# A change to a kernel

A Trainium2 kernel in raw Bass. Each change is traced through the code before it is run; then its result is given, and at the end why.

## The inputs

From the reference program:

~~~python
D_MODEL = 1024
BATCH = 1
SEQ = 512
DEPTH = 2
DEC_BATCH = 8
DEC_SEQ = 8
PAST_LEN = 256
PAGE_SIZE = 128
EPS = 1e-6
DN_HEADS = 4
DN_HEAD_DIM = 128
DN_WIDTH = DN_HEADS * DN_HEAD_DIM
CONV_WIDTH = 4
DN_CHUNK = 64
SWA_GROUPS = ((128, 1), (512, 4), (2048, 16))
N_SWA_GROUPS = len(SWA_GROUPS)
SWA_HEADS = 4
SWA_HEAD_DIM = 64
SWA_WIDTH = N_SWA_GROUPS * SWA_HEADS * SWA_HEAD_DIM
SWA_OUT = SWA_HEADS * SWA_HEAD_DIM
SWA_BLOCK = 128
ROPE_THETA = 10000.0
POOL_WINDOWS = (2, 4, 8, 16)
N_POOL_GROUPS = len(POOL_WINDOWS)
POOL_GROUP = 384
POOL_WIDTH = N_POOL_GROUPS * POOL_GROUP
POOL_BUF = max(POOL_WINDOWS) - 1
N_BRANCH = 3
IN_SIZES = (3 * DN_WIDTH, DN_WIDTH, DN_HEADS, DN_HEADS, 3 * SWA_WIDTH, POOL_WIDTH, N_BRANCH * D_MODEL)
IN_COLS = sum(IN_SIZES)
PEER_KEYS = 128
PEER_EXPERTS = PEER_KEYS * PEER_KEYS
PEER_HEADS = 8
PEER_TOPK = 16
PEER_DKEY = 256
PEER_BLOCK = 128
kernel_name = "hybrid_deltanet_dilated_pool_peer_step"
~~~

The reference program's inputs, by name, type and shape:

~~~text
x_prompt: float32 [1, 512, 1024]
x_sample: float32 [8, 8, 1024]
state_delta: float32 [2, 8, 4, 128, 128]
state_conv: float32 [2, 8, 3, 1536]
cache_win0: float32 [2, 8, 128, 2, 4, 64]
cache_win1: float32 [2, 8, 256, 2, 4, 64]
cache_win2: float32 [2, 8, 256, 2, 4, 64]
state_pool: float32 [2, 8, 15, 1536]
norm_mix: float32 [2, 1024]
w_in: float32 [2, 1024, 8968]
conv_w: float32 [2, 4, 1536]
a_log: float32 [2, 4]
dt_bias: float32 [2, 4]
dn_norm: float32 [2, 128]
w_pool: float32 [2, 4, 384, 384]
pool_scale: float32 [2, 1536]
w_branch: float32 [2, 2304, 1024]
w_out: float32 [2, 1024, 1024]
norm_ffn: float32 [2, 1024]
peer_query: float32 [2, 1024, 2048]
peer_subkeys: float32 [2, 2, 128, 128]
peer_up: float32 [2, 16384, 1024]
peer_down: float32 [2, 16384, 1024]
norm_final: float32 [1024]
~~~

## The kernel

This version passes the check below. Parts that the changes do not touch are left out, as marked.

~~~python
import math
import numpy as np
from contextlib import ExitStack
import concourse.bass as bass
from concourse import mybir
F32 = mybir.dt.float32
U32 = mybir.dt.uint32
ALU = mybir.AluOpType
ACT = mybir.ActivationFunctionType
AX = mybir.AxisListType
D = 1024
DEPTH = 2
SEQ, NB, NT = 512, 8, 8
PAST = 256
EPS = 1e-6
H, HD = 4, 128
QKV = 3 * H * HD
CONV = 4
GROUPS = ((128, 1), (512, 4), (2048, 16))
SLOTS, SD = 4, 64
SW = len(GROUPS) * SLOTS * SD
POOLS = (2, 4, 8, 16)
PG = 384
PW = len(POOLS) * PG
PBUF = max(POOLS) - 1
C_Z, C_AB, C_B = QKV, QKV + 512, QKV + 512 + 2 * H
C_U = C_B + 3 * SW
C_G = C_U + PW
IN_COLS = C_G + 3 * D
KEYS, PH, TOPK = 128, 8, 16
EXPERTS = KEYS * KEYS
NQ = PH * 2
P = 128
TILES = 5
KT = D // P
NS = NB * NT
TOK = SEQ + NS
HALF = TOK // 2
ROWS = [P, P, P, P, NS]
LEVELS = 7
_names = {}
def fresh(name):
    _names[name] = _names.get(name, 0) + 1
    return f"{name}_{_names[name]}"
# ... lines 45 to 47 left out
CONST = {}
# ... lines 49 to 52 left out
    CONST[_name] = (_at, _n)
# ... lines 54 to 56 left out
def constants():
# ... lines 58 to 74 left out
    for _, dil in GROUPS[1:]:
# ... lines 76 to 81 left out
    for _, dil in GROUPS[1:]:
        seg.append((PAST + t - np.arange(PAST)[None]) % dil == 0)
    for _, dil in GROUPS:
# ... lines 85 to 91 left out
    cnt = [1.0 / np.minimum(float(w), np.arange(16) + 1.0) for w in POOLS]
    put("count", np.tile(np.stack(cnt)[None], (P, 1, 1)))
# ... lines 94 to 97 left out
class Semaphores:
    def __init__(self, make, keep):
        self.loaded = make("loaded")
        self.loaded2 = make("loaded2")
        self.loaded3 = make("loaded3")
        self.map0 = make("map0")
        self.map1 = make("map1")
# ... lines 105 to 113 stand in the diff
        self.link_pool = make("link_pool")
        self.pe_a = make("pe_a")
        self.pe_b = make("pe_b")
        self.pe_c = make("pe_c")
        self.pe_d = make("pe_d")
        self.pe_e = make("pe_e")
        self.act_a = make("act_a")
        self.act_b = make("act_b")
        self.act_c = make("act_c")
        self.act_d = make("act_d")
        self.act_e = make("act_e")
        self.dve_a = make("dve_a")
        self.dve_b = make("dve_b")
        self.dve_c = make("dve_c")
        self.dve_d = make("dve_d")
        self.dve_e = make("dve_e")
        self.pool_a = make("pool_a")
# ... lines 131 to 133 left out
        self.filled = make("filled")
# ... lines 135 to 144 left out
        self.gate_in = make("gate_in")
# ... lines 146 to 162 left out
        self.normed = make("normed")
        self.turned = make("turned")
        self.out_done = make("out_done")
        self.st_scaled = make("st_scaled")
# ... lines 167 to 172 stand in the diff
        self.gate_stored = [keep(f"gate_stored{i}") for i in range(GATE_OUT)]
# ... lines 174 to 179 stand in the diff
    def __call__(self, ins):
        ins.then_inc(self.sem, 1)
        self.n += 1
        self.eng.wait_ge(self.sem, self.base + self.n)
def bc(ap, dim, n):
    v = ap.unsqueeze(dim)
    shape = list(v.shape)
    shape[dim] = n
    return v.broadcast_to(shape)
def table(g, name, rows=P):
    o, n = CONST[name]
    return g.consts[0:rows, o:o + n]
def ident(g, rows=P):
    return table(g, "ident", rows)[:, 0:rows]
def layer(ap, l):
    names = " ".join(f"d{i}" for i in range(len(ap.shape) - 1))
    first = names.split(" ")[0]
    return ap[bass.ds(l, 1)].rearrange(f"a {names} -> (a {first}) {names[len(first) + 1:]}")
def clear_semaphores(nc, g):
    with nc.Block() as block:
        @block.gpsimd
# ... lines 201 to 211 stand in the diff
                sp.dma_start(gam[:], gamma.broadcast_to([P, D])).then_inc(s.loaded, 16)
                for to, src in sources:
                    sp.dma_start(to, src).then_inc(s.loaded3, 16)
                if sources:
                    sp.wait_ge(s.loaded3, 16 * len(sources))
# ... lines 217 to 271 left out
        last = nc.tensor.matmul(part_b(g, u), weights(k), rhs(k)[:, HALF:TOK], start=k == 0, stop=k == nk - 1)
    last.then_inc(done, 1)
def part_a(g, u):
    return g.ps[:, u % BANKS_A, 0:HALF]
def part_b(g, u):
    return g.ps[:, BANKS_A + u % BANKS_B, 0:HALF]
def part_b_prompt(g, u):
    return part_b(g, u)[:, 0:SEQ - HALF]
def part_b_samples(g, u):
    return part_b(g, u)[:, SEQ - HALF:HALF].rearrange("p (b j) -> p b j", b=NB)
def load_slabs(sp, g, ring, sources, ahead=0):
    slab = (g.s.slab0, g.s.slab1)
    for i, src in enumerate(sources):
# ... lines 285 to 290 left out
def slab_ready(eng, g, i, ahead=0):
    if i >= ahead:
        eng.wait_ge((g.s.slab0, g.s.slab1)[i % 2], 16 * ((i - ahead) // 2 + 1))
def slab_view(ring, i, nk, w):
    return ring[:, i % 2, 0:nk * w].rearrange("p (k c) -> p k c", k=nk)
def rows_of(w):
    return w.rearrange("(k p) c -> p k c", p=P)
# ... lines 298 to 320 stand in the diff
    wab = sb("wab", [P, KT, 8])
    ext, tail = sb("ext", [P, 12, EXT]), sb("tail", [P, 12, 27])
    vrows, old, new = sb("vrows", [61, P]), sb("old", [24, QKV]), sb("new", [27, QKV])
    sq, rn = sb("sq", [P, 4, TOK]), sb("rn", [P, NORMED, TOK])
    ones = g.ones
    samples = ext[:, :, EXT_S:EXT].rearrange("p c (b j) -> p c b j", b=NB)
# ... lines 327 to 376 left out
        def _(pool):
            nc.gpsimd.memset(ext[:, :, 0:CONV - 1], 0.0).then_inc(s.filled, 1)
            nc.gpsimd.memset(ab[:], 0.0).then_inc(s.filled, 1)
# ... lines 380 to 481 left out
    qT = lambda n, h: cc[:, h, cols(n)]
# ... lines 483 to 488 left out
    bank = lambda b, r, w: g.ps[0:r, b, 0:H * w].rearrange("p (h c) -> p h c", h=H)
    depth = [LEVELS, LEVELS, LEVELS, LEVELS, 3]
    steps = [[(n, k - 1 - n) for n in reversed(range(TILES)) if 0 <= k - 1 - n < depth[n]] for k in range(TILES + LEVELS)]
    units = [unit for step in steps for unit in step]
# ... lines 493 to 716 left out
    sq, rn, junk = kbg[:, 2, 0:H * NS], kbg[:, 3, 0:H * NS], kbg[:, 3, H * NS:H * NS + HD]
# ... lines 718 to 925 left out
            def means(n):
                dve.wait_ge(s.squared, n + 1)
                link(nc.vector.tensor_scalar(mean[:, n], mean[:, n], 1.0 / HD, EPS, ALU.mult, ALU.add))
                nc.vector.reciprocal(mean[:, n], mean[:, n]).then_inc(s.mean_in, 1)
# ... lines 930 to 984 left out
GATE_UNITS = 3 * KT
GATE_RING = 3
GATE_OUT = 2
class Gates:
    def __init__(self, nc, g, t, l, sb):
        self.nc, self.g, self.l = nc, g, l
        self.w = rows_of(layer(t["w_in"], l))
        self.rows = layer(t["gate_rows"], l)
        self.ring, self.out = sb("gate_ring", [P, GATE_RING, KT, P]), sb("gate_out", [P, GATE_OUT, TOK])
    def load(self, eng, i):
        j, b = divmod(i, 3)
        c = C_G + b * D + j * P
        eng.dma_start(self.ring[:, i % GATE_RING], self.w[:, :, c:c + P]).then_inc(self.g.s.gate_weights[i % GATE_RING], 16)
# ... lines 998 to 1002 left out
    def project(self, pe, v):
        nc, g, s = self.nc, self.g, self.g.s
        i, at = v // 2, v % 2 * HALF
# ... lines 1006 to 1013 left out
    def copy(self, act, v):
        g, s = self.g, self.g.s
        i, at = v // 2, v % 2 * HALF
        if v % 2 == 0 and (self.l or i >= GATE_OUT):
# ... lines 1018 to 1042 stand in the diff
    s = g.s
    ring = sb("ring", [P, 2, KT * WB])
    qk = sb("qk", [P, TILES, 2 * SW])
    tmp = sb("tmp", [P, 2, 4 * 24 * 32])
# ... lines 1047 to 1052 left out
    def store_rows(eng, kv, done):
        count = 0
        for i in range(3):
            src = lambda n: (qk[0:ROWS[n], n, SW + i * 256:SW + (i + 1) * 256], value(n)[:, i * 256:(i + 1) * 256])[kv]
# ... lines 1057 to 1067 left out
        def _(sp):
            load_slabs(sp, g, ring, [rows_of(w_in)[:, :, C_B + i * WB:C_B + (i + 1) * WB] for i in range(6)])
            sp.wait_ge(s.dve_a, 2 * TILES)
            sp.wait_ge(s.stored, store_rows(sp, 0, s.stored))
# ... lines 1072 to 1147 left out
def window_prompt(nc, g, l, vals, qkT, gates, sb):
    s = g.s
    sc, pT = sb("sc", [P, 2, 1280]), sb("pT", [P, 2, 10, P])
    stat = sb("stat", [P, 2, 4])
    units = [(n, h) for n in range(4) for h in range(SLOTS)]
    qT = lambda n, i, h: qkT[(h % 2) * SD:(h % 2 + 1) * SD, 2 * i + h // 2, cols(n)]
    kTt = lambda m0, m1, i, h: qkT[(h % 2) * SD:(h % 2 + 1) * SD, 6 + 2 * i + h // 2, m0 * P:m1 * P]
    def segments(n):
        out, at = [], 0
# ... lines 1157 to 1163 left out
    with nc.Block() as block:
        @block.gpsimd
        def _(pool):
            for i in range(len(units)):
                gates.store(pool, i)
            pool.wait_ge(s.values_stored, (l + 1) * VALUE_STORES)
# ... lines 1170 to 1233 left out
        def _(dve):
# ... lines 1235 to 1255 left out
            for u in range(len(units)):
# ... lines 1257 to 1259 left out
                dve.wait_ge(s.act_a, u + 1)
                link(nc.vector.reciprocal(stat[:, u % 2, 3:4], stat[:, u % 2, 2:3]))
                nc.vector.tensor_scalar(sc[:, u % 2, 0:w], sc[:, u % 2, 0:w], stat[:, u % 2, 3:4], None, ALU.mult).then_inc(s.dve_b, 1)
                if u:
# ... lines 1264 to 1270 stand in the diff
    apart = sb("apart", [P, 6, NB, 2, NT])
    sT = sb("sT", [P, 20, NS])
    sc, pT, stat = sb("sc", [NS, 2, 832]), sb("pT", [P, 2, 8, NS]), sb("stat", [NS, 2, 4])
# ... lines 1274 to 1280 left out
    with nc.Block() as block:
        @block.gpsimd
        def _(pool):
            for i in range(done, GATE_UNITS):
                gates.store(pool, i)
            for i in range(GATE_OUT):
                pool.wait_ge(s.gate_stored[i], 16 * (l + 1) * (GATE_UNITS // GATE_OUT))
        @block.sync
        def _(sp):
            for b in range(NB):
                if b >= RING:
                    sp.wait_ge(s.act_a, 3 * (b - RING + 1))
                for i, (j0, j1) in enumerate(((0, 1), (1, 3), (3, 5))):
                    sp.dma_start(kc[:, b % RING, j0:j1], caches[i][b, 0:(j1 - j0) * P, 0].rearrange("(m p) c -> p m c", p=P)
# ... lines 1295 to 1300 stand in the diff
                pe.wait_ge(key_rows[b % RING], 48 * (b // RING + 1))
                for q in range(3):
                    if b:
                        pe.wait_ge(s.act_a, 3 * (b - 1) + q + 1)
# ... lines 1305 to 1396 left out
        def _(dve):
# ... lines 1398 to 1418 left out
            for h in range(SLOTS):
# ... lines 1420 to 1423 left out
                nc.vector.tensor_scalar(sc[:, h % 2], sc[:, h % 2], stat[:, h % 2, 3:4], None, ALU.mult).then_inc(s.dve_d, 1)
                dve.wait_ge(s.pe_e, h + 1)
                r = (h % 2) * SD
                nc.vector.tensor_copy(g.ob[r:r + SD, h // 2, SEQ:TOK], g.ps[r:r + SD, 1 + h % 2, 0:NS]).then_inc(s.dve_c, 1)
# ... lines 1428 to 1605 stand in the diff
                pe.wait_ge(s.loaded, 16)
                pe.wait_ge(s.dve_b, KT)
                for u in range(8):
# ... lines 1609 to 1616 left out
                for k in range(KT):
                    for i in range(2):
                        last = nc.tensor.matmul(g.ps[i * NS:(i + 1) * NS, 4, :], merged[:, k, cols(4)], w_out[:, k, i * 512:(i + 1) * 512],
                                                start=k == 0, stop=k == KT - 1)
                last.then_inc(s.pe_b, 1)
# ... lines 1622 to 1636 stand in the diff
                    dve.wait_ge(s.dve_a, u + 1)
                    if b:
                        link(nc.vector.tensor_tensor(merged[:, j, :], merged[:, j, :], term[:], ALU.add))
# ... lines 1640 to 1654 left out
        parts, at = [], 0
        for shape in ((KT, TOK), (3, KT, P), (2, P), (2, P)):
# ... lines 1657 to 1661 left out
        self.hT, self.ring, self.keys, self.keysT = parts
class Router:
    def __init__(self, nc, g, sb, sc, sc0, ids, gates):
        self.nc, self.g, self.sc, self.sc0, self.ids, self.gates = nc, g, sc, sc0, ids, gates
        self.top, self.at = sb("top", [P, 2, TOPK]), sb("at", [P, 2, TOPK], U32)
# ... lines 1667 to 1707 left out
        gt = self.gates[self.chosen(n, h)]
        if i >= 2:
            act.wait_ge(s.gate_ready, i - 1)
        self.nc.scalar.activation(gt, gt, ACT.Exp, accum_out=self.den[0:r, i % 2, 0:1]).then_inc(s.gate_exp, 1)
    def normalise(self, dve, link, n, h):
        v, s, r, i = self.nc.vector, self.g.s, ROWS[n], n * PH + h
        gt = self.gates[self.chosen(n, h)]
# ... lines 1715 to 1717 left out
GROUP = 2
DIAGS = 8
CHOICES = PH * TOPK
# ... lines 1721 to 1723 left out
STEP = TOPK // GROUP
EARLY, LATE = 8, 4
PLACES = EARLY + LATE
EXTENDED = 13 * EARLY
Q_RING = 3
# ... lines 1729 to 1735 left out
TURN = [PLACE[:q].count(PLACE[q]) for q in range(PAIRS)]
def score_expert_stage(nc, g, t, l, rows, sc, sc0, ids, gates, router, late, w_q, sb):
    s = g.s
# ... lines 1739 to 1745 stand in the diff
    unit_ring = (s.slab0, s.slab1, s.map0)
    heads = [(n, h) for n in range(TILES) for h in range(PH)]
    slots = {}
# ... lines 1749 to 1924 left out
def build(nc, t, o):
    with ExitStack() as ctx:
        g = State()
        sb = lambda name, shape, dt=F32: ctx.enter_context(nc.sbuf_tensor(fresh(name), shape, dt))
        numbers = []
        def keep(name):
            return ctx.enter_context(nc.semaphore(name))
        def make(name):
            sem = keep(name)
            numbers.append(sem.num)
            return sem
        g.s = Semaphores(make, keep)
        numbers.sort()
        g.runs, first = [], numbers[0]
        for a, b in zip(numbers, numbers[1:] + [None]):
            if b != a + 1:
                g.runs.append((first, a))
                first = b
        s = g.s
# ... lines 1944 to 1949 stand in the diff
            def _(sp):
                sp.dma_start(g.consts[:], t["consts"]).then_inc(s.loaded, 16)
                sp.dma_start(g.x[:, 0:4, :], t["x_prompt"][0].rearrange("(n p) d -> p n d", p=P)).then_inc(s.loaded, 16)
                sp.dma_start(g.x[0:NS, 4, :], t["x_sample"].rearrange("b t d -> (b t) d")).then_inc(s.loaded, 16)
                sp.wait_ge(s.loaded, 48)
            @block.gpsimd
            def _(pool):
                nc.gpsimd.memset(g.ones[:], 1.0).then_inc(s.filled, 1)
                nc.gpsimd.memset(g.before[:], 0.0).then_inc(s.filled, 1)
# ... lines 1959 to 1986 stand in the diff
                    sp.dma_start(o["y_p"][0].rearrange("(n p) d -> p n d", p=P), rows[:, 0:4, :]).then_inc(s.stored, 16)
                    sp.dma_start(o["y_s"].rearrange("b t d -> (b t) d"), rows[0:NS, 4, :]).then_inc(s.stored, 16)
                    sp.wait_ge(s.stored, 32)
# ... lines 1990 to 1993 left out
def win(i, prompt):
    rows = min(GROUPS[i][0], SEQ if prompt else PAST + NT)
# ... lines 1996 to 2010 left out
    t["gate_rows"] = nc.dram_tensor("gate_rows", (DEPTH, GATE_UNITS, P, TOK), F32, kind="Internal").ap()
# ... lines 2012 to 2015 left out
~~~

## The check

Each version is built for the chip and then run in the instruction-level simulator with its race detector on. The run must end, and the outputs must be finite and agree with the reference within bounds. A version can fail by a data race, a semaphore race, a deadlock, NaN or inf, wrong values, a read of memory that it has not written, or a refusal by the build. The simulator fills memory that was never written with NaN and refuses most reads of bytes that still belong to an earlier tile. The race detector takes semaphore waits and drains, with what follows from them, as order. Queue order serves between TensorE's matmuls and transposes, except in the row-tile case below; on another engine it does not order a compute instruction's write after an earlier compute instruction's read, whatever the distance. It also counts as data races, when nothing orders them, two engines on one PSUM bank and 32-partition quadrant, reads included; two matmuls from different row tiles of one tiling mode into one bank and quadrant; and two Pool instructions in which different Q7 cores both read or both write the same 16 partitions, the cores being counted from each operand's start partition. A wait on an engine's compute instruction covers its earlier compute instructions. Most reads of SBUF or PSUM bytes last written under another tensor's name are refused, padding included.

## Change 1, to the kernel above

~~~diff
--- before.py
+++ after.py
@@ -105,9 +105,6 @@
         self.slab0 = make("slab0")
         self.slab1 = make("slab1")
         self.slab_free = make("slab_free")
-        self.gate_rows_in0 = make("gate_rows_in0")
-        self.gate_rows_in1 = make("gate_rows_in1")
-        self.gate_rows_in2 = make("gate_rows_in2")
         self.stored = make("stored")
         self.link_act = make("link_act")
         self.link_dve = make("link_dve")
@@ -167,6 +164,8 @@
         self.ab_read = make("ab_read")
         self.banks_read = make("banks_read")
         self.stored2 = keep("stored2")
+        self.pool_slab = keep("pool_slab")
+        self.merge_in = [keep(f"merge_in{i}") for i in range(MERGE_RING)]
         self.gate_weights = [keep(f"gate_weights{i}") for i in range(GATE_RING)]
         self.gate_sum = keep("gate_sum")
         self.gate_copied = keep("gate_copied")
@@ -174,6 +173,18 @@
         self.pair = [keep(f"pair{i}") for i in range(PLACES)]
 class State:
     pass
+AT_MIX, AT_LATE, AT_WORK = 0, 8192, 16384
+AT_OC = AT_WORK + 16384
+class Room:
+    def __init__(self, nc, at, end):
+        self.nc, self.at, self.end = nc, at, end
+    def __call__(self, name, shape, dt=F32):
+        at = self.at
+        self.at += -(-4 * math.prod(shape[1:]) // 32) * 32
+        assert self.at <= self.end, (name, self.at - self.end)
+        return self.nc.alloc_sbuf_tensor_at(fresh(name), shape, dt, offset=at)
+    def above(self):
+        return Room(self.nc, self.at, self.end)
 class Link:
     def __init__(self, eng, sem):
         self.eng, self.sem, self.n, self.base = eng, sem, 0, 0
@@ -201,11 +212,10 @@
         def _(pool):
             for first, last in g.runs:
                 pool.sem_clear(range(first, last + 1))
-def norm_stage(nc, g, gamma, rows, transposed=True, sources=()):
+def norm_stage(nc, g, gamma, rows, sb, transposed=True, sources=()):
     s = g.s
-    with ExitStack() as ctx:
-        sb = lambda name, shape: ctx.enter_context(nc.sbuf_tensor(fresh(name), shape, F32))
-        gam, junk, ss = sb("gam", [P, D]), sb("junk", [P, D]), sb("ss", [P, 8])
+    gam, junk, ss = sb("gam", [P, D]), sb("junk", [P, D]), sb("ss", [P, 8])
+    if True:
         with nc.Block() as block:
             @block.sync
             def _(sp):
@@ -298,23 +308,20 @@
 EXT = CONV - 1 + SEQ + NB * (CONV - 1 + NT)
 EXT_S = CONV - 1 + SEQ
 def delta_stage(nc, g, t, o, l):
-    s = g.s
     w_in = layer(t["w_in"], l)
-    with ExitStack() as ctx:
-        sb = lambda name, shape, dt=F32, c=ctx: c.enter_context(nc.sbuf_tensor(fresh(name), shape, dt))
-        zT, cc = sb("zT", [P, 4, TOK]), sb("cc", [P, 12, TOK])
-        vecs, ab = sb("vecs", [P, 64]), sb("ab", [P, TILES, 8])
-        heads, gb = sb("heads", [P, 8]), sb("gb", [P, TILES, 8])
-        with ExitStack() as inner:
-            ring = sb("ring", [P, 2, 4096], F32, inner)
-            slabs = [rows_of(w_in)[:, :, i * 512:(i + 1) * 512] for i in range(4)]
-            with ExitStack() as first:
-                norm_stage(nc, g, t["norm_mix"][bass.ds(l, 1)], sb("rows", [P, TILES, D], F32, first),
-                           sources=[(slab_view(ring, i, KT, 512), slabs[i]) for i in range(2)])
-            delta_in(nc, g, t, o, l, w_in, zT, cc, vecs, ab, heads, ring, slabs, lambda n, sh: sb(n, sh, F32, inner))
-        clear_semaphores(nc, g)
-        with ExitStack() as inner:
-            delta_chunks(nc, g, t, o, l, zT, cc, vecs, ab, heads, gb, lambda n, sh: sb(n, sh, F32, inner))
+    sb = g.space(AT_LATE)
+    zT, cc = sb("zT", [P, 4, TOK]), sb("cc", [P, 12, TOK])
+    vecs, ab = sb("vecs", [P, 64]), sb("ab", [P, TILES, 8])
+    heads, gb = sb("heads", [P, 8]), sb("gb", [P, TILES, 8])
+    inner, chunks = sb.above(), sb.above()
+    ring = inner("ring", [P, 2, 4096])
+    slabs = [rows_of(w_in)[:, :, i * 512:(i + 1) * 512] for i in range(4)]
+    first = inner.above()
+    norm_stage(nc, g, t["norm_mix"][bass.ds(l, 1)], first("rows", [P, TILES, D]), first,
+               sources=[(slab_view(ring, i, KT, 512), slabs[i]) for i in range(2)])
+    delta_in(nc, g, t, o, l, w_in, zT, cc, vecs, ab, heads, ring, slabs, inner)
+    clear_semaphores(nc, g)
+    delta_chunks(nc, g, t, o, l, zT, cc, vecs, ab, heads, gb, chunks)
 NORMED = 2 * H
 def delta_in(nc, g, t, o, l, w_in, zT, cc, vecs, ab, heads, ring, slabs, sb):
     s = g.s
@@ -1018,25 +1025,20 @@
             act.wait_ge(s.gate_stored[i % GATE_OUT], 16 * (self.l * (GATE_UNITS // GATE_OUT) + i // GATE_OUT))
         act.wait_ge(s.gate_sum, self.l * 2 * GATE_UNITS + v + 1)
         self.nc.scalar.copy(self.out[:, i % GATE_OUT, at:at + HALF], g.ps[:, 7, 0:HALF]).then_inc(s.gate_copied, 1)
-def window_stage(nc, g, t, o, l):
-    s = g.s
+def window_stage(nc, g, t, o, l, slots):
     w_in = layer(t["w_in"], l)
-    with ExitStack() as ctx:
-        sb = lambda name, shape, c=ctx: c.enter_context(nc.sbuf_tensor(fresh(name), shape, F32))
-        vals_s, qkT_s = sb("vals_s", [P, SW]), sb("qkT_s", [P, 12, NS])
-        gates = Gates(nc, g, t, l, sb)
-        with ExitStack() as prompt:
-            vals = sb("vals", [P, 4, SW], prompt)
-            qkT = sb("qkT", [P, 12, SEQ], prompt)
-            with ExitStack() as inner:
-                window_in(nc, g, t, o, l, w_in, vals, vals_s, qkT, qkT_s, gates, lambda n, sh: sb(n, sh, inner))
-            clear_semaphores(nc, g)
-            with ExitStack() as inner:
-                window_prompt(nc, g, l, vals, qkT, gates, lambda n, sh: sb(n, sh, inner))
-            clear_semaphores(nc, g)
-        with ExitStack() as inner:
-            window_samples(nc, g, t, l, vals_s, qkT_s, gates, lambda n, sh: sb(n, sh, inner))
-        clear_semaphores(nc, g)
+    late, sb = g.space(AT_LATE), g.space(AT_WORK)
+    qkT = late("qkT", [P, 12, SEQ])
+    vals_s, qkT_s = late("vals_s", [P, SW]), late("qkT_s", [P, 12, NS])
+    gates = Gates(nc, g, t, l, sb)
+    samples = sb.above()
+    vals = sb("vals", [P, 4, SW])
+    window_in(nc, g, t, o, l, w_in, vals, vals_s, qkT, qkT_s, gates, sb.above())
+    clear_semaphores(nc, g)
+    window_prompt(nc, g, l, vals, qkT, gates, sb.above())
+    clear_semaphores(nc, g)
+    window_samples(nc, g, t, l, vals_s, qkT_s, gates, samples, slots)
+    clear_semaphores(nc, g)
 WB = 384
 VALUE_STORES = 16 * 12
 def window_in(nc, g, t, o, l, w_in, vals, vals_s, qkT, qkT_s, gates, sb):
@@ -1264,7 +1266,7 @@
                     last(u - 1)
             last(len(units) - 1)
 RING = 4
-def window_samples(nc, g, t, l, vals_s, qkT_s, gates, sb):
+def window_samples(nc, g, t, l, vals_s, qkT_s, gates, sb, slots):
     s = g.s
     kc, vc = sb("kc", [P, RING, 5, 256]), sb("vc", [P, NB, 5, 256])
     kTc = sb("kTc", [P, 2, 10, P])
@@ -1295,6 +1297,7 @@
                                  ).then_inc(key_rows[b % RING], 16)
             for j, (i, m) in enumerate(tiles):
                 sp.dma_start(vc[:, :, j], caches[i][:, m * P:(m + 1) * P, 1].rearrange("b p c -> p b c")).then_inc(s.loaded2, 16)
+            sp.dma_start(pool_slab(slots, 0), pool_weights(t, l, 0)).then_inc(s.pool_slab, 16)
         @block.tensor
         def _(pe):
             def keys(b):
@@ -1428,178 +1431,253 @@
 UP = PBUF + SEQ
 US = PBUF + NT
 UW = UP + NB * US
-def pool_stage(nc, g, t, o, l, oc):
+POOL_UNITS = PW // P
+POOL_ORDER = list(reversed(range(POOL_UNITS)))
+POOL_SLABS = POOL_UNITS // 4
+SLOT = 4096
+def pool_weights(t, l, i):
+    c = C_U + (POOL_SLABS - 1 - i) * 512
+    return rows_of(layer(t["w_in"], l))[:, :, c:c + 512]
+def pool_slab(slots, i):
+    return slots[i % 2][:].rearrange("p (k c) -> p k c", k=KT)
+def pool_stage(nc, g, t, o, l, oc, slots, merge):
     s = g.s
-    w_in = layer(t["w_in"], l)
-    with ExitStack() as ctx:
-        sb = lambda name, shape: ctx.enter_context(nc.sbuf_tensor(fresh(name), shape, F32))
-        ring, wp = sb("ring", [P, 2, 4096]), sb("wp", [P, 2, 3, PG])
-        ext, sums, spare = sb("ext", [P, 2, 3, UW]), sb("sums", [P, 3, UW]), sb("spare", [P, 3, UW])
-        diff = sb("diff", [P, 2, 3, TOK])
-        old, tail = sb("old", [NB * PBUF, PW]), sb("tail", [P, 3, PBUF + NS])
-        new = sb("new", [PBUF + NS, PW])
-        smp = lambda i, c: ext[:, i, c, UP:UW].rearrange("p (b j) -> p b j", b=NB)
-        pool_p, pool_s = layer(o["pool_p"], l), layer(o["pool_s"], l)
-        G = len(POOLS)
+    sb, high = g.space(AT_WORK), g.space(AT_OC + PW // P * TOK)
+    wp, ext = sb("wp", [P, 2, 3, PG]), sb("ext", [P, 2, 3, UW])
+    sums, spare = sb("sums", [P, 2, UW]), sb("spare", [P, 2, UW])
+    diff = sb("diff", [P, 2, 3, TOK])
+    tail = sb("tail", [P, 2, 3, PBUF + NS])
+    new, old = high("new", [PBUF + NS, PW]), high("old", [NB * PBUF, PW])
+    smp = lambda i, c: ext[:, i, c, UP:UW].rearrange("p (b j) -> p b j", b=NB)
+    pool_p, pool_s = layer(o["pool_p"], l), layer(o["pool_s"], l)
+    G = len(POOLS)
+    maps_in = (s.map0, s.map1)
+    group = lambda k: G - 1 - k
+    unit = lambda p: divmod(POOL_ORDER[p], 3)
+    bank_a = lambda p: g.ps[:, p % 2, 0:HALF]
+    bank_b = lambda p: g.ps[:, 2 + p % 2, 0:HALF]
+    map_bank = lambda m: g.ps[:, 4 + m % 3, 0:HALF]
+    with nc.Block() as block:
+        @block.sync
+        def _(sp):
+            sp.dma_start(old[:], layer(t["state_pool"], l).rearrange("b j c -> (b j) c")).then_inc(s.loaded, 16)
+            sp.dma_start(pool_slab(slots, 1), pool_weights(t, l, 1)).then_inc(s.slab0, 16)
+            for k in range(2):
+                sp.dma_start(wp[:, k], rows_of(layer(t["w_pool"], l)[group(k)])).then_inc(maps_in[k], 16)
+            sp.dma_start(pool_s[:, 0:PBUF - NT], layer(t["state_pool"], l)[:, NT:PBUF]).then_inc(s.stored, 16)
+            sp.wait_ge(s.slab_free, 1)
+            sp.dma_start(pool_slab(slots, 2), pool_weights(t, l, 2)).then_inc(s.slab1, 16)
+            sp.wait_ge(s.pe_d, 6)
+            sp.dma_start(wp[:, 0], rows_of(layer(t["w_pool"], l)[group(2)])).then_inc(maps_in[0], 16)
+            sp.wait_ge(s.slab_free, 2)
+            merge.load(sp, 0)
+            sp.wait_ge(s.pe_d, 12)
+            sp.dma_start(wp[:, 1], rows_of(layer(t["w_pool"], l)[group(3)])).then_inc(maps_in[1], 16)
+            sp.wait_ge(s.slab_free, 3)
+            merge.load(sp, 1)
+            merge.load(sp, 2)
+            sp.wait_ge(s.act_c, G)
+            sp.dma_start(pool_p[0], new[0:PBUF]).then_inc(s.stored, 16)
+            for b in range(NB):
+                sp.dma_start(pool_s[b, PBUF - NT:], new[PBUF + b * NT:PBUF + (b + 1) * NT]).then_inc(s.stored, 16)
+            sp.wait_ge(s.stored, 16 * (2 + NB))
+        @block.gpsimd
+        def _(pool):
+            for i in range(2):
+                nc.gpsimd.memset(ext[:, i, :, 0:PBUF], 0.0).then_inc(s.filled, 1)
+            pool.wait_ge(s.filled, 2)
+            for k in range(G):
+                i = k % 2
+                pool.wait_ge(s.dve_a, 6 * k + 6)
+                if k >= 2:
+                    pool.wait_ge(s.pe_c, k - 1)
+                nc.gpsimd.tensor_copy(tail[:, i, :, 0:PBUF], ext[:, i, :, UP - PBUF:UP]).then_inc(s.pool_a, 1)
+                nc.gpsimd.tensor_copy(tail[:, i, :, PBUF:].rearrange("p c (b j) -> p c b j", b=NB),
+                                      ext[:, i, :, UP:UW].rearrange("p c (b j) -> p c b j", b=NB)[:, :, :, PBUF:]).then_inc(s.pool_a, 1)
+        @block.tensor
+        def _(pe):
+            def old_rows(k):
+                gi = group(k)
+                if k:
+                    pe.wait_ge(s.act_c, k - 1)
+                else:
+                    pe.wait_ge(s.loaded, 16)
+                for c in range(3):
+                    last = nc.tensor.transpose(g.ps[:, 7, c * 120:(c + 1) * 120], old[:, (3 * gi + c) * P:(3 * gi + c + 1) * P],
+                                               ident(g, 120))
+                last.then_inc(s.pe_b, 1)
+            def tails(k):
+                pe.wait_ge(s.pool_a, 2 * k + 2)
+                pe.wait_ge(s.dve_b, min(k + 2, G))
+                for c in range(3):
+                    last = nc.tensor.transpose(g.ps[0:PBUF + NS, 7, c * P:(c + 1) * P], tail[:, k % 2, c, :], ident(g))
+                last.then_inc(s.pe_c, 1)
+            def maps(k):
+                pe.wait_ge(maps_in[k % 2], 16 * (k // 2 + 1))
+                pe.wait_ge(s.dve_c, 3 * k + 3)
+                for c in range(3):
+                    for a in range(2):
+                        m = 6 * k + 2 * c + a
+                        if m >= 3:
+                            pe.wait_ge(s.act_d, m - 2)
+                        for i in range(3):
+                            last = nc.tensor.matmul(map_bank(m), wp[:, k % 2, i, c * P:(c + 1) * P],
+                                                    diff[:, k % 2, i, a * HALF:(a + 1) * HALF], start=i == 0, stop=i == 2)
+                        last.then_inc(s.pe_d, 1)
+            def raw(p):
+                u = POOL_ORDER[p]
+                w = pool_slab(slots, p // 4)
+                if p == 0:
+                    pe.wait_ge(s.pool_slab, 16 * (l + 1))
+                elif p % 4 == 0:
+                    pe.wait_ge((s.slab1, s.slab0)[p // 4 % 2], 16)
+                if p >= 2:
+                    pe.wait_ge(s.act_a, p - 1)
+                    pe.wait_ge(s.dve_a, 2 * (p - 1))
+                for k in range(KT):
+                    weights = w[:, k, (u % 4) * P:(u % 4 + 1) * P]
+                    nc.tensor.matmul(bank_a(p), weights, g.hT[:, k, 0:HALF], start=k == 0, stop=k == KT - 1)
+                    last = nc.tensor.matmul(bank_b(p), weights, g.hT[:, k, HALF:TOK], start=k == 0, stop=k == KT - 1)
+                last.then_inc(s.pe_a, 1)
+                if p % 4 == 3:
+                    pe.wait_ge(s.pe_a, p + 1)
+                    pe.sem_inc(s.slab_free, 1)
+            for k in range(G):
+                raw(3 * k)
+                if k == 0:
+                    old_rows(0)
+                else:
+                    tails(k - 1)
+                raw(3 * k + 1)
+                if k:
+                    maps(k - 1)
+                raw(3 * k + 2)
+                if k + 1 < G:
+                    old_rows(k + 1)
+            tails(G - 1)
+            maps(G - 1)
+        @block.scalar
+        def _(act):
+            def raw(p):
+                k, c = p // 3, unit(p)[1]
+                if k >= 2:
+                    act.wait_ge(s.dve_c, 3 * (k - 1))
+                    act.wait_ge(s.pool_a, 2 * (k - 1))
+                act.wait_ge(s.pe_a, p + 1)
+                nc.scalar.copy(ext[:, k % 2, c, PBUF:PBUF + HALF], bank_a(p)).then_inc(s.act_a, 1)
+            def rows(k):
+                gi = group(k)
+                act.wait_ge(s.pe_c, k + 1)
+                nc.scalar.copy(new[:, gi * PG:(gi + 1) * PG], g.ps[0:PBUF + NS, 7, 0:PG]).then_inc(s.act_c, 1)
+            def scale(k):
+                for c in range(3):
+                    u = 3 * group(k) + c
+                    for a in range(2):
+                        m = 6 * k + 2 * c + a
+                        act.wait_ge(s.pe_d, m + 1)
+                        nc.scalar.mul(oc[:, u, a * HALF:(a + 1) * HALF], map_bank(m), g.pscale[:, u:u + 1]).then_inc(s.act_d, 1)
+            for k in range(G):
+                raw(3 * k)
+                if k:
+                    rows(k - 1)
+                raw(3 * k + 1)
+                if k:
+                    scale(k - 1)
+                raw(3 * k + 2)
+            rows(G - 1)
+            scale(G - 1)
+        @block.vector
+        def _(dve):
+            link = Link(dve, s.link_dve)
+            o_c, _ = CONST["count"]
+            def old_rows(k):
+                dve.wait_ge(s.pe_b, k + 1)
+                if k >= 2:
+                    dve.wait_ge(s.pool_a, 2 * (k - 1))
+                nc.vector.tensor_copy(ext[:, k % 2, :, UP:UW].rearrange("p c (b j) -> p c b j", b=NB)[:, :, :, 0:PBUF],
+                                      g.ps[:, 7, 0:360].rearrange("p (c b j) -> p c b j", c=3, b=NB)).then_inc(s.dve_b, 1)
+            def raw(p):
+                k, c = p // 3, unit(p)[1]
+                dve.wait_ge(s.pe_a, p + 1)
+                nc.vector.tensor_copy(ext[:, k % 2, c, PBUF + HALF:UP], bank_b(p)[:, 0:SEQ - HALF]).then_inc(s.dve_a, 1)
+                nc.vector.tensor_copy(smp(k % 2, c)[:, :, PBUF:], bank_b(p)[:, SEQ - HALF:HALF].rearrange("p (b j) -> p b j", b=NB)
+                                      ).then_inc(s.dve_a, 1)
+            def means(p):
+                k, (gi, c) = p // 3, unit(p)
+                w, e, d = POOLS[gi], ext[:, k % 2, c], diff[:, k % 2, c]
+                dve.wait_ge(s.act_a, p + 1)
+                dve.wait_ge(s.dve_a, 2 * p + 2)
+                dve.wait_ge(s.dve_b, k + 1)
+                dve.wait_ge(s.filled, 2)
+                src, other, span = sums[:, p % 2], spare[:, p % 2], 2
+                link(nc.vector.tensor_tensor(src[:, 1:UW], e[:, 1:UW], e[:, 0:UW - 1], ALU.add))
+                while span < w:
+                    link(nc.vector.tensor_tensor(other[:, 2 * span - 1:UW], src[:, 2 * span - 1:UW], src[:, span - 1:UW - span], ALU.add))
+                    src, other, span = other, src, 2 * span
+                if k >= 2:
+                    dve.wait_ge(s.pe_d, 6 * (k - 1))
+                link(nc.vector.scalar_tensor_tensor(out=d[:, 0:SEQ], in0=src[:, PBUF:UP], scalar=1.0 / w, in1=e[:, PBUF:UP],
+                                                    op0=ALU.mult, op1=ALU.subtract))
+                nc.vector.scalar_tensor_tensor(out=d[:, SEQ:TOK].rearrange("p (b j) -> p b j", b=NB),
+                                               in0=src[:, UP:UW].rearrange("p (b j) -> p b j", b=NB)[:, :, PBUF:], scalar=1.0 / w,
+                                               in1=smp(k % 2, c)[:, :, PBUF:], op0=ALU.mult, op1=ALU.subtract).then_inc(s.link_dve, 1)
+                link.n += 1
+                cnt = g.consts[:, o_c + gi * 16:o_c + (gi + 1) * 16]
+                link(nc.vector.tensor_tensor(d[:, 0:16], src[:, PBUF:PBUF + 16], cnt, ALU.mult))
+                nc.vector.tensor_tensor(d[:, 0:16], d[:, 0:16], e[:, PBUF:PBUF + 16], ALU.subtract).then_inc(s.dve_c, 1)
+            for p in range(POOL_UNITS):
+                raw(p)
+                if p == 0:
+                    old_rows(0)
+                means(p)
+                if p % 3 == 2 and p + 1 < POOL_UNITS:
+                    old_rows(p // 3 + 1)
+    clear_semaphores(nc, g)
+BRANCHES = ((4, 0), (2, 4), (12, 6))
+MERGE_RING = 3
+class Merge:
+    def __init__(self, g, t, l, slots):
+        self.g, self.l, self.slots = g, l, slots
+        self.w_b, self.logits = rows_of(layer(t["w_branch"], l)), layer(t["gate_rows"], l)
+    def slot(self, j):
+        return self.slots[(1, 0, 2)[j % MERGE_RING]]
+    def weights(self, j):
+        return self.slot(j)[:, 0:18 * P].rearrange("p (k c) -> p k c", k=18)
+    def gate(self, j):
+        return self.slot(j)[:, 18 * P:18 * P + 3 * TOK].rearrange("p (b c) -> p b c", b=3)
+    def load(self, sp, j):
+        sem = self.g.s.merge_in[j % MERGE_RING]
+        sp.dma_start(self.weights(j), self.w_b[:, :, j * P:(j + 1) * P]).then_inc(sem, 16)
+        sp.dma_start(self.gate(j), self.logits[3 * j:3 * j + 3].rearrange("b p c -> p b c")).then_inc(sem, 16)
+    def loaded(self, eng, j):
+        uses = len(range(j % MERGE_RING, KT, MERGE_RING))
+        eng.wait_ge(self.g.s.merge_in[j % MERGE_RING], 32 * (self.l * uses + j // MERGE_RING + 1))
+def merge_stage(nc, g, t, l, oc, merge):
+    s = g.s
+    w_o = rows_of(layer(t["w_out"], l))
+    src = (g.oa, g.ob, oc)
+    sb = g.space(AT_WORK)
+    merged, w_out, term = sb("merged", [P, KT, TOK]), sb("w_out", [P, KT, D]), sb("term", [P, TOK])
+    units = [(j, b) for j in range(KT) for b in range(3)]
+    if True:
         with nc.Block() as block:
             @block.sync
             def _(sp):
-                sp.dma_start(old[:], layer(t["state_pool"], l).rearrange("b j c -> (b j) c")).then_inc(s.loaded, 16)
-                sp.dma_start(pool_s[:, 0:PBUF - NT], layer(t["state_pool"], l)[:, NT:PBUF]).then_inc(s.stored, 16)
-                load_slabs(sp, g, ring, [rows_of(w_in)[:, :, C_U + i * 512:C_U + (i + 1) * 512] for i in range(3)])
-                for gi in range(G):
-                    if gi >= 2:
-                        sp.wait_ge(s.pe_d, 3 * (gi - 1))
-                    sp.dma_start(wp[:, gi % 2], rows_of(layer(t["w_pool"], l)[gi])).then_inc((s.map0, s.map1)[gi % 2], 16)
-                sp.wait_ge(s.act_c, G)
-                sp.dma_start(pool_p[0], new[0:PBUF]).then_inc(s.stored, 16)
-                for b in range(NB):
-                    sp.dma_start(pool_s[b, PBUF - NT:], new[PBUF + b * NT:PBUF + (b + 1) * NT]).then_inc(s.stored, 16)
-                sp.wait_ge(s.stored, 16 * (2 + NB))
-            @block.gpsimd
-            def _(pool):
-                for i in range(2):
-                    nc.gpsimd.memset(ext[:, i, :, 0:PBUF], 0.0).then_inc(s.filled, 1)
-            @block.tensor
-            def _(pe):
-                def maps(gi):
-                    pe.wait_ge((s.map0, s.map1)[gi % 2], 16 * (gi // 2 + 1))
-                    pe.wait_ge(s.dve_c, gi + 1)
-                    for c in range(3):
-                        u = 3 * gi + c
-                        if u:
-                            pe.wait_ge(s.act_d, 2 * u)
-                        for k in range(3):
-                            nc.tensor.matmul(g.ps[:, 6, :], wp[:, gi % 2, k, c * P:(c + 1) * P], diff[:, gi % 2, k, 0:SEQ],
-                                             start=k == 0, stop=k == 2)
-                            last = nc.tensor.matmul(g.ps[:, 7, 0:NS], wp[:, gi % 2, k, c * P:(c + 1) * P], diff[:, gi % 2, k, SEQ:TOK],
-                                                    start=k == 0, stop=k == 2)
-                        last.then_inc(s.pe_d, 1)
-                pe.wait_ge(s.loaded, 16)
-                for gi in range(G):
-                    if gi:
-                        pe.wait_ge(s.dve_b, gi)
-                    for c in range(3):
-                        last = nc.tensor.transpose(g.ps[:, 5, c * 120:(c + 1) * 120], old[:, (3 * gi + c) * P:(3 * gi + c + 1) * P],
-                                                   ident(g, 120))
-                    last.then_inc(s.pe_b, 1)
-                    for u in range(3 * gi, 3 * gi + 3):
-                        if u % 4 == 0:
-                            slab_ready(pe, g, u // 4)
-                        w = slab_view(ring, u // 4, KT, 512)
-                        project(nc, g, pe, u, lambda k: w[:, k, (u % 4) * P:(u % 4 + 1) * P], lambda k: g.hT[:, k, :], KT,
-                                s.pe_a, s.act_a, s.dve_a)
-                        if u % 4 == 3:
-                            pe.wait_ge(s.pe_a, u + 1)
-                            pe.sem_inc(s.slab_free, 1)
-                    pe.wait_ge(s.dve_b, gi + 1)
-                    for c in range(3):
-                        last = nc.tensor.transpose(g.ps[0:PBUF + NS, 5, c * P:(c + 1) * P], tail[:, c, :], ident(g))
-                    last.then_inc(s.pe_c, 1)
-                    pe.wait_ge(s.act_c, gi + 1)
-                    if gi:
-                        maps(gi - 1)
-                maps(G - 1)
-            @block.scalar
-            def _(act):
-                def scale(gi):
-                    for c in range(3):
-                        u = 3 * gi + c
-                        act.wait_ge(s.pe_d, u + 1)
-                        nc.scalar.mul(oc[:, u, 0:SEQ], g.ps[:, 6, :], g.pscale[:, u:u + 1]).then_inc(s.act_d, 1)
-                        nc.scalar.mul(oc[:, u, SEQ:TOK], g.ps[:, 7, 0:NS], g.pscale[:, u:u + 1]).then_inc(s.act_d, 1)
-                for gi in range(G):
-                    if gi >= 2:
-                        act.wait_ge(s.dve_c, gi - 1)
-                    for u in range(3 * gi, 3 * gi + 3):
-                        act.wait_ge(s.pe_a, u + 1)
-                        nc.scalar.copy(ext[:, gi % 2, u % 3, PBUF:PBUF + HALF], part_a(g, u)).then_inc(s.act_a, 1)
-                    act.wait_ge(s.pe_c, gi + 1)
-                    nc.scalar.copy(new[:, gi * PG:(gi + 1) * PG], g.ps[0:PBUF + NS, 5, 0:PG]).then_inc(s.act_c, 1)
-                    if gi:
-                        scale(gi - 1)
-                scale(G - 1)
-            @block.vector
-            def _(dve):
-                link = Link(dve, s.link_dve)
-                for gi, w in enumerate(POOLS):
-                    i = gi % 2
-                    e = ext[:, i]
-                    dve.wait_ge(s.pe_b, gi + 1)
-                    for c in range(3):
-                        link(nc.vector.tensor_copy(smp(i, c)[:, :, 0:PBUF],
-                                                   g.ps[:, 5, c * 120:(c + 1) * 120].rearrange("p (b j) -> p b j", b=NB)))
-                    for u in range(3 * gi, 3 * gi + 3):
-                        dve.wait_ge(s.pe_a, u + 1)
-                        nc.vector.tensor_copy(ext[:, i, u % 3, PBUF + HALF:UP], part_b_prompt(g, u)).then_inc(s.dve_a, 1)
-                        nc.vector.tensor_copy(smp(i, u % 3)[:, :, PBUF:], part_b_samples(g, u)).then_inc(s.dve_a, 1)
-                    dve.wait_ge(s.act_a, 3 * gi + 3)
-                    dve.wait_ge(s.dve_a, 6 * gi + 6)
-                    dve.wait_ge(s.filled, 2)
-                    for c in range(3):
-                        link(nc.vector.tensor_copy(tail[:, c, PBUF:].rearrange("p (b j) -> p b j", b=NB), smp(i, c)[:, :, PBUF:]))
-                    nc.vector.tensor_copy(tail[:, :, 0:PBUF], e[:, :, UP - PBUF:UP]).then_inc(s.dve_b, 1)
-                    link(nc.vector.tensor_tensor(sums[:, :, 1:UW], e[:, :, 1:UW], e[:, :, 0:UW - 1], ALU.add))
-                    src, span = sums, 2
-                    while span < w:
-                        dst = spare if src is sums else sums
-                        link(nc.vector.tensor_tensor(dst[:, :, 2 * span - 1:UW], src[:, :, 2 * span - 1:UW],
-                                                     src[:, :, span - 1:UW - span], ALU.add))
-                        src, span = dst, 2 * span
-                    if gi >= 2:
-                        dve.wait_ge(s.pe_d, 3 * (gi - 1))
-                    d = diff[:, i]
-                    link(nc.vector.scalar_tensor_tensor(out=d[:, :, 0:SEQ], in0=src[:, :, PBUF:UP], scalar=1.0 / w,
-                                                        in1=e[:, :, PBUF:UP], op0=ALU.mult, op1=ALU.subtract))
-                    o_c, _ = CONST["count"]
-                    cnt = g.consts[:, o_c + gi * 16:o_c + (gi + 1) * 16]
-                    link(nc.vector.tensor_tensor(d[:, :, 0:16], src[:, :, PBUF:PBUF + 16], bc(cnt, 1, 3), ALU.mult))
-                    link(nc.vector.tensor_tensor(d[:, :, 0:16], d[:, :, 0:16], e[:, :, PBUF:PBUF + 16], ALU.subtract))
-                    for c in range(3):
-                        last = nc.vector.scalar_tensor_tensor(
-                            out=d[:, c, SEQ:TOK].rearrange("p (b j) -> p b j", b=NB),
-                            in0=src[:, c, UP:UW].rearrange("p (b j) -> p b j", b=NB)[:, :, PBUF:], scalar=1.0 / w,
-                            in1=smp(i, c)[:, :, PBUF:], op0=ALU.mult, op1=ALU.subtract)
-                        if c < 2:
-                            link(last)
-                    last.then_inc(s.dve_c, 1)
-    clear_semaphores(nc, g)
-BRANCHES = ((4, 0), (2, 4), (12, 6))
-MERGE_RING = 3
-def merge_stage(nc, g, t, l, oc):
-    s = g.s
-    w_b, w_o, logits = rows_of(layer(t["w_branch"], l)), rows_of(layer(t["w_out"], l)), layer(t["gate_rows"], l)
-    src = (g.oa, g.ob, oc)
-    with ExitStack() as ctx:
-        sb = lambda name, shape: ctx.enter_context(nc.sbuf_tensor(fresh(name), shape, F32))
-        merged, w_out = sb("merged", [P, KT, TOK]), sb("w_out", [P, KT, D])
-        ring, gate = sb("ring", [P, MERGE_RING, 18, P]), sb("gate", [P, MERGE_RING, 3, TOK])
-        term = sb("term", [P, TOK])
-        units = [(j, b) for j in range(KT) for b in range(3)]
-        weights, gate_in = (s.slab0, s.slab1, s.map0), (s.gate_rows_in0, s.gate_rows_in1, s.gate_rows_in2)
-        with nc.Block() as block:
-            @block.sync
-            def _(sp):
-                for j in range(KT):
-                    r = j % MERGE_RING
-                    if j >= MERGE_RING:
-                        sp.wait_ge(s.pe_a, 3 * (j - MERGE_RING + 1))
-                    sp.dma_start(ring[:, r], w_b[:, :, j * P:(j + 1) * P]).then_inc(weights[r], 16)
-                    if j >= MERGE_RING:
-                        sp.wait_ge(s.dve_a, 3 * (j - MERGE_RING + 1))
-                    sp.dma_start(gate[:, r], logits[3 * j:3 * j + 3].rearrange("b p c -> p b c")).then_inc(gate_in[r], 16)
-                    if j == MERGE_RING - 1:
-                        sp.dma_start(w_out[:], w_o).then_inc(s.loaded, 16)
+                sp.dma_start(w_out[:], w_o).then_inc(s.loaded, 16)
+                for j in range(MERGE_RING, KT):
+                    sp.wait_ge(s.pe_a, 3 * (j - MERGE_RING + 1))
+                    sp.wait_ge(s.dve_a, 3 * (j - MERGE_RING + 1))
+                    merge.load(sp, j)
             @block.tensor
             def _(pe):
                 for u, (j, b) in enumerate(units):
                     if b == 0:
-                        pe.wait_ge(weights[j % MERGE_RING], 16 * (j // MERGE_RING + 1))
+                        merge.loaded(pe, j)
                     if u >= 2:
                         pe.wait_ge(s.dve_a, u - 1)
                     nk, k0 = BRANCHES[b]
                     for k in range(nk):
-                        w = ring[:, j % MERGE_RING, k0 + k, :]
+                        w = merge.weights(j)[:, k0 + k, :]
                         nc.tensor.matmul(g.ps[:, u % 2, 0:HALF], w, src[b][:, k, 0:HALF], start=k == 0, stop=k == nk - 1)
                         last = nc.tensor.matmul(g.ps[:, 2 + u % 2, 0:HALF], w, src[b][:, k, HALF:TOK], start=k == 0, stop=k == nk - 1)
                     last.then_inc(s.pe_a, 1)
@@ -1622,15 +1700,15 @@
             @block.scalar
             def _(act):
                 for j in range(KT):
-                    act.wait_ge(gate_in[j % MERGE_RING], 16 * (j // MERGE_RING + 1))
-                    nc.scalar.activation(gate[:, j % MERGE_RING], gate[:, j % MERGE_RING], ACT.Sigmoid).then_inc(s.act_a, 1)
+                    merge.loaded(act, j)
+                    nc.scalar.activation(merge.gate(j), merge.gate(j), ACT.Sigmoid).then_inc(s.act_a, 1)
             @block.vector
             def _(dve):
                 link = Link(dve, s.link_dve)
                 for u, (j, b) in enumerate(units):
                     dve.wait_ge(s.act_a, j + 1)
                     dve.wait_ge(s.pe_a, u + 1)
-                    to, gt = (merged[:, j, :] if b == 0 else term[:]), gate[:, j % MERGE_RING, b]
+                    to, gt = (merged[:, j, :] if b == 0 else term[:]), merge.gate(j)[:, b]
                     nc.vector.tensor_tensor(to[:, 0:HALF], gt[:, 0:HALF], g.ps[:, u % 2, 0:HALF], ALU.mult).then_inc(s.link_dve, 1)
                     link.n += 1
                     nc.vector.tensor_tensor(to[:, HALF:TOK], gt[:, HALF:TOK], g.ps[:, 2 + u % 2, 0:HALF], ALU.mult).then_inc(s.dve_a, 1)
@@ -1739,7 +1817,7 @@
     table_rows = t["peer"].rearrange("l e d -> (l e) d")
     groups = [COUNT[n] // GROUP for n in range(TILES)]
     landed = lambda q: 16 * (l * USES[PLACE[q]] + TURN[q] + 1)
-    early, qT = sb("early", [P, EARLY, 2 * D]), sb("qT", [P, 2, TOK])
+    early, qT = g.space(AT_WORK)("early", [P, EARLY, 2 * D]), sb("qT", [P, 2, TOK])
     dot, gel, weight = (sb(name, [P, 2, GROUP]) for name in ("dot", "gel", "weight"))
     diag = sb("diag", [P, DIAGS, P])
     place = lambda q: early[:, PLACE[q]] if PLACE[q] < EARLY else late.places[:, PLACE[q] - EARLY]
@@ -1944,6 +2022,9 @@
         g.consts, g.ones = sb("consts_sb", [P, N_CONST]), sb("ones", [P, P])
         g.x, g.pscale = sb("x", [P, TILES, D]), sb("pscale", [P, PW // P])
         g.before = sb("before", [P, 1])
+        floor, top = nc.sbuf_base, nc.sbuf_top
+        floor = -(-floor // 32) * 32
+        g.space = lambda at: Room(nc, floor + 4 * at, top)
         g.ps = ctx.enter_context(nc.psum_tensor("ps", [P, 8, 512], F32))
         with nc.Block() as block:
             @block.sync
@@ -1959,28 +2040,29 @@
                 pool.wait_ge(s.filled, 2)
         clear_semaphores(nc, g)
         for l in range(DEPTH):
-            with ExitStack() as mix:
-                sbm = lambda name, shape: mix.enter_context(nc.sbuf_tensor(fresh(name), shape, F32))
-                g.hT = sbm("hT", [P, KT, TOK])
-                g.oa, g.ob = sbm("oa", [P, H, TOK]), sbm("ob", [P, 2, TOK])
-                delta_stage(nc, g, t, o, l)
-                window_stage(nc, g, t, o, l)
-                oc = sbm("oc", [P, PW // P, TOK])
-                pool_stage(nc, g, t, o, l, oc)
-                merge_stage(nc, g, t, l, oc)
-            with ExitStack() as ffn:
-                sbf = lambda name, shape, dt=F32: ffn.enter_context(nc.sbuf_tensor(fresh(name), shape, dt))
-                rows, ids, gates = sbf("rows", [P, TILES, D]), sbf("ids", [P, TILES, CHOICES], U32), sbf("gates", [P, TILES, CHOICES])
-                sc, sc0 = sbf("sc", [P, TILES - 1, NQ, KEYS]), sbf("sc", [P, 2, 2, KEYS])
-                router = Router(nc, g, sbf, sc, sc0, ids, gates)
-                late = Late(sbf("late", [P, LATE * 2 * D]))
-                g.hT = late.hT
-                w_q = lambda u: rows_of(layer(t["peer_query"], l))[:, :, u * P:(u + 1) * P]
-                norm_stage(nc, g, t["norm_ffn"][bass.ds(l, 1)], rows, sources=[(late.ring[:, u], w_q(u)) for u in range(Q_RING)])
-                score_expert_stage(nc, g, t, l, rows, sc, sc0, ids, gates, router, late, w_q, sbf)
+            mix = g.space(AT_MIX)
+            g.hT = mix("hT", [P, KT, TOK])
+            g.oa, g.ob = mix("oa", [P, H, TOK]), mix("ob", [P, 2, TOK])
+            delta_stage(nc, g, t, o, l)
+            slots = [g.space(AT_LATE + i * SLOT)("slot", [P, SLOT]) for i in range(2)]
+            window_stage(nc, g, t, o, l, slots)
+            oc = g.space(AT_OC)("oc", [P, PW // P, TOK])
+            merge = Merge(g, t, l, slots + [g.space(AT_MIX)("slot", [P, SLOT])])
+            pool_stage(nc, g, t, o, l, oc, slots, merge)
+            merge_stage(nc, g, t, l, oc, merge)
+            ffn = g.space(AT_OC)
+            rows, ids, gates = ffn("rows", [P, TILES, D]), ffn("ids", [P, TILES, CHOICES], U32), ffn("gates", [P, TILES, CHOICES])
+            sc, sc0 = g.space(AT_MIX)("sc", [P, TILES - 1, NQ, KEYS]), ffn("sc", [P, 2, 2, KEYS])
+            router = Router(nc, g, ffn, sc, sc0, ids, gates)
+            late = Late(g.space(AT_LATE)("late", [P, LATE * 2 * D]))
+            g.hT = late.hT
+            w_q = lambda u: rows_of(layer(t["peer_query"], l))[:, :, u * P:(u + 1) * P]
+            norm_stage(nc, g, t["norm_ffn"][bass.ds(l, 1)], rows, g.space(AT_WORK),
+                       sources=[(late.ring[:, u], w_q(u)) for u in range(Q_RING)])
+            score_expert_stage(nc, g, t, l, rows, sc, sc0, ids, gates, router, late, w_q, ffn)
         with ExitStack() as last:
-            rows = last.enter_context(nc.sbuf_tensor(fresh("rows"), [P, TILES, D], F32))
-            norm_stage(nc, g, t["norm_final"], rows, transposed=False)
+            rows = g.space(AT_LATE)("rows", [P, TILES, D])
+            norm_stage(nc, g, t["norm_final"], rows, g.space(AT_WORK), transposed=False)
             with nc.Block() as block:
                 @block.sync
                 def _(sp):
~~~

### Trace

1. Diff, in order.
   - Semaphores: `gate_rows_in0..2` go; kept `pool_slab` and `merge_in[3]` come.
   - `Room` hands out SBUF at fixed word offsets: AT_MIX 0, AT_LATE 8192, AT_WORK 16384, AT_OC 32768.
   - `norm_stage`, `delta_stage` and `window_stage` take Rooms.
   - `window_samples` loads pool slab 0 early, into `slots[0]`.
   - `pool_stage` is rewritten: banks 0-1 `bank_a`, 2-3 `bank_b`, 4-6 `map_bank`, 7 for `old_rows` and `tails`; Pool copies the tails; groups run 3 to 0.
   - `Merge` prefetches tiles 0-2 from the pool stage.
   - `early`, `late` and `sc` move to fixed places.

2. Does `Room` overlap live tensors?
   - `hT` 4608 + `oa` 2304 + `ob` 1152 = 8064 words, under 8192.
   - In the window stage, `qkT` 6144 + `vals_s` 768 + `qkT_s` 768 = 7680, under 8192.
   - Pool work is `wp` 2304, `ext` 4266, `sums` and `spare` 1422 each, `diff` 3456, `tail` 474: 13344, under 16384.
   - Merge work is 4608 + 8192 + 576 = 13376, also under.
   - `sc` is 4*16*128 = 8192 and ends at AT_LATE; `late` is 8192 and ends at AT_WORK; `early` is 16384 and ends at AT_OC.
   The regions meet without overlapping. The sum against `top` needs N_CONST, whose lines are left out, so it cannot be formed.

3. Does the early load of slab 0 overwrite something live? It covers words 8192-12288, where `qkT` lay. `qkT` is last used by `window_prompt`, an earlier block. `vals_s` starts at 8192+6144 = 14336, beyond the slot. The reader uses `pe.wait_ge(s.pool_slab, 16 * (l + 1))` on a kept semaphore, so 16 and 32 for the two layers. Closed.

4. Slab hand-over. Slab 1 signals `slab0` and slab 2 signals `slab1`; `(s.slab1, s.slab0)[p // 4 % 2]` gives `slab0` at p=4 and `slab1` at p=8. Slab 2 overwrites slot 0 only after `slab_free` 1, that is after p=3. Merge tile 0 takes `slots[1]` after `slab_free` 2 (p=7). Tiles 1 and 2 take `slots[0]` and the bytes of `hT` after `slab_free` 3 (p=11, the last reader of `hT`). All three orders hold.

5. Merge counts. A slot holds 2304 + 1728 = 4032 of 4096 words. The uses per layer are 3, 3 and 2. For l=1, j=2 the wait is 32*(2+0+1) = 96, matching two earlier uses and this one. Tile j=3 reloads after `pe_a` 3 and `dve_a` 3; j=7 after 15 of each, which covers tile 4. Both DMAs of one tile are waited together at the full 32. Closed.

6. Project banks. `raw(p)` on PE waits `act_a` p-1 and `dve_a` 2(p-1). At p=2 these are 1 and 2, both from unit 0, which used banks 0 and 2. At p=11 they are 10 and 20, covering unit 9. Banks 0-3 are safe.

7. Map banks. Product m reuses the bank of m-3 and waits `act_d` m-2: at m=3 that is 1, at m=23 it is 21. Group k=2 overwrites `wp[:, 0]` after `pe_d` 6, which is `maps(0)` complete. `diff` for k=2 waits `pe_d` 6 too. Closed.

8. Bank 7. PE issue order: raw0, old_rows(0), raw1, raw2, old_rows(1), raw3, tails(0), raw4, maps(0), raw5, old_rows(2), and so on. Bank 7 is therefore used as old0, old1, tails0, old2, tails1, old3, tails2, tails3. Who orders each change of owner?
   - tails(0) after old1: `pe.wait_ge(s.dve_b, min(k + 2, G))` asks for 2. Covered.
   - old2 after tails0: `pe.wait_ge(s.act_c, k - 1)` asks for 1, the `rows(0)` copy. Covered.
   - tails(3) after tails(2): `pool_a` 8 and `dve_b` 4 say nothing of `rows(2)` directly; question kept for step 10.
   - old1 after old0: the same `act_c` line asks for 0. It waits for nothing.

9. Can another wait cover old1 after old0? The reader is DVE's `tensor_copy(... g.ps[:, 7, 0:360] ...)` in `old_rows(0)`, which signals `dve_b` 1. DVE order is `raw(0)` (`dve_a` 1 and 2), `old_rows(0)`, `means(0)`, `raw(1)` (`dve_a` 3 and 4). Before old1, PE has waited only for `loaded` 16, `pool_slab`, and in raw2 `act_a` 1 and `dve_a` 2. The increment to `dve_a` 2 precedes the bank-7 copy on DVE, so it does not cover it. `act_a` 1 is ACT's copy of unit 0, which depends on `pe_a` alone. The first `dve_a` wait that would cover the copy is raw3's value 4, issued after old1. SP signals bring nothing from DVE either: slab 1 is not awaited until p=4. So PE transposes into bank 7, columns 0-360, all partitions, with no order against DVE's read of the same bytes. The Trainium skill's PSUM page makes a TensorE write and a VectorE access in one bank and quadrant a collision that hardware does not arbitrate. The intervening raw1 and raw2 may keep them apart in time, but that is no semaphore order.

10. The remaining bank-7 case. tails(3) follows tails(2) after raw10, maps(2) and raw11. raw11 asks for `act_a` 10, the copy of unit 9, which precedes `rows(2)` on ACT. maps(2) has m up to 17 and asks for `act_d` 15; `scale(2)` comes after `rows(2)` on ACT, so `act_d` 13 or more, from product 12 on, covers `rows(2)`. Closed.

11. `ext` and tails. Pool's copies at group k wait `dve_a` 6k+6. Do they also cover ACT's half? They read columns from UP-15 = 512, while ACT's half ends at 15+288 = 303, so only DVE's part is read. `old_rows(k)` on DVE for k>=2 waits `pool_a` 2(k-1) before rewriting that slot; `raw` follows it. ACT waits `dve_c` and `pool_a`. `tail` reuse waits `pe_c` k-1. DVE's own rewrites of `sums` follow later linked waits. Closed.

12. Weighing. The missing `dve_b` 1 before `old_rows(1)` is present on every schedule, in layer 0, with no data dependence. No certain build refusal or deadlock appeared; space at the top stays uncomputed. The forecast is a race report on PSUM bank 7 between the PE transposes of `old_rows(1)` and the DVE copy of `old_rows(0)`.

Verdict before the run: it fails with a data race (chance of passing: 6 in 100).

### Result

The version failed with a data race.

~~~text
PsumBankConflict: PSUM bank conflict (core 0): PE WRITE(ps) and the earlier DVE READ(ps) both use PSUM bank 7, partitions 0-31, and nothing orders them: the earlier instruction is DVE instruction #512 and engine PE is only synchronized with DVE instructions through #511.
Prior Instruction I-6114 : DVE TensorCopy wait:S[pe_b]>=1 out=[dt.float32@ext_2_5595_set+527:[[4266, 128], [711, 3], [23, 8], [1, 15]]] in=[dt.float32@ps_set+3584:[[4096, 128], [1, 360]]]  update:S[dve_b]++1
Current Instruction I-5712 :  PE Matmult wait:S[act_c]>=0 out=[dt.float32@ps_set+3584:[[4096, 128], [1, 120]]] in=[dt.float32@consts_sb_1_set:[[4248, 120], [1, 120]], dt.float32@old_2_5601_set+768:[[1536, 120], [1, 128]]] start_tensor_calc=True stop_tensor_calc=True is_transpose=True tile_size=(128, 128) tile_position=(0, 0) 
~~~

## Trying a fix

Steps 8 and 9 found it: DVE #512, which updates `dve_b`, is the copy in `old_rows(0)`; the PE transpose with `act_c>=0` is `old_rows(1)`, at column 768 of `old`, and is synchronized only through #511. It needs `dve_b` 1; later bank-7 handovers already have waits.

~~~diff
--- before.py
+++ after.py
@@ -1500,4 +1500,5 @@
                 gi = group(k)
                 if k:
+                    pe.wait_ge(s.dve_b, k)
                     pe.wait_ge(s.act_c, k - 1)
                 else:
~~~

`dve_b` k is the DVE copy of group k-1, so `old_rows(1)` now follows the read of bank 7. That copy needs only `pe_b` 1 and unit 0, both issued earlier by PE, so no cycle arises. For k of 2 and 3, `tails` already asked for as much. No count or space changes. The remaining risk is a later fault that the early stop hid, in merge, the fixed places or layer 1; those printed orders recount cleanly. Chance of passing: 83 in 100.

The patched version passed the check.

The run confirms that waiting for `dve_b` k before the old-row transposes clears the report; the patched version was not run on a chip. The patch cures the fault. Only k=1 gains order, since at k of 2 and 3 the earlier `tails` have already waited for that count. The prefetches, fixed places and shared bank 7 stay; all that is given up is freedom to start `old_rows(1)` before the copy ends.

## Why change 1 failed

The deciding rule is the check's: TensorE and VectorE accesses to one PSUM bank and quadrant need an order that follows from semaphore waits or drains, and an increment by an instruction before the reader does not cover it. The Trainium skill's PSUM page agrees that hardware does not arbitrate such a pair. Before the change, `pe.wait_ge(s.dve_b, gi + 1)` ahead of one group's tail transposes already put the next group's old-row transposes after DVE's copies out of the bank, and `pe.wait_ge(s.dve_b, gi)` asked for the same count again. The rewrite dropped the second wait and moved `old_rows(1)` ahead of `tails(0)`, which holds the first `dve_b` wait.

On a chip (not run), raw(2)'s 16 matmuls stand between `dve_a` 2 and the transpose, so the copy would likely finish first. Nothing guarantees that, so harm is unclear.

The trace in hindsight. The forecast before the change's run was right, by the reported cause. Steps 8 and 9 decided it: the first read the `act_c` wait as 0, and the second found that no other wait covers the copy. Step 2 left the space sum open because the lines with N_CONST are left out; the run got past the build, and the patched version passed, which settles space.

To carry over. When a rewrite shares one PSUM bank between alternating uses, run every wait formula at the first trips: a threshold of 0 orders nothing, and an increment made just before the reader does not cover that reader.
